# A change to a kernel

A Trainium2 kernel in raw Bass. Each change is traced through the code before it is run; then its result is given, and at the end why.

## The inputs

From the reference program:

~~~python
D_MODEL = 1024
BATCH = 1
SEQ = 512
DEPTH = 1
EPS = 1e-6
ATTN_GROUPS = ((128, 1), (512, 4), (2048, 16))
N_GROUPS = 3
HEADS_PER_GROUP = 8
HEAD_DIM = 64
ATTN_WIDTH = HEADS_PER_GROUP * HEAD_DIM
N_ATTN_HEADS = N_GROUPS * HEADS_PER_GROUP
ATTN_QKV_COLS = N_GROUPS * 3 * ATTN_WIDTH
NUM_BUCKETS = 32
REL_MAX_DISTANCE = 1024
NEG_INF = -1e30
HG_HEADS = 8
HG_DK = D_MODEL // HG_HEADS
HG_DV = D_MODEL // HG_HEADS
HG_WIDTH = HG_HEADS * HG_DV
HG_CHUNK = 32
SPLIT_SIZES = (ATTN_QKV_COLS, ATTN_WIDTH, HG_WIDTH, HG_WIDTH, HG_WIDTH, HG_WIDTH, HG_WIDTH, D_MODEL, D_MODEL)
IN_COLS = ATTN_QKV_COLS + ATTN_WIDTH + 5 * HG_WIDTH + 2 * D_MODEL
DEPTH_2 = 2
GRID_W = 64
CTX_LEN = 256
ROPE_BASE = 10000.0
Q_BLOCK = 128
MLA_HEADS = D_MODEL // 128
MLA_NOPE = 64
MLA_ROPE = 32
MLA_QK = MLA_NOPE + MLA_ROPE
MLA_V = 64
Q_LORA = 3 * D_MODEL // 8
KV_LORA = D_MODEL // 4
MLA_IN = Q_LORA + KV_LORA + MLA_ROPE
CONV_CH = D_MODEL // 2
CONV_K = 31
EVEN_IN = MLA_IN + 2 * CONV_CH
def setup_inputs(seed=0):
    out = dict(first_inputs(seed))
    for name, value in second_inputs(seed + 1).items():
        if name != "x":
            out[name + "_2"] = value
    return out
def setup_inputs(seed=0):
    import zlib
    import numpy as np
    out = dict(_drawn_inputs(seed))
    spreads = {}
    factors = {'norm_w': 3.387,
     'q_norm_w': 8.0,
     'k_norm_w': 8.0,
     'rel_bias': 3.243,
     'lb_fwd': 2.718,
     'lb_bwd': 2.696,
     'hg_norm_w': 6.39,
     'ada_b_2': 3.071,
     'norm1_g_2': 4.514,
     'norm2_g_2': 3.748,
     'mla_q_norm_2': 8.0,
     'mla_w_uq_2': 3.321,
     'mla_kv_norm_2': 8.0,
     'mla_q_g_2': 8.0,
     'mla_k_g_2': 8.0,
     'cv_dw_b_2': 8.0,
     'cv_ln_g_2': 6.342,
     'cv_ln_b_2': 27.902,
     'rw_w2_2': 7.208,
     'rw_a2_2': 3.444,
     'rw_k_k_2': 200.0,
     'rw_k_a_2': 30.043,
     'rw_r_k_2': 3.926,
     'rw_gn_g_2': 64.0,
     'rw_gn_b_2': 200.0,
     'na_q_g_2': 21.482,
     'na_k_g_2': 22.069,
     'na_rpb_2': 25.338,
     'rw_a0_2': 3.941}
    for name, (base, spread) in spreads.items():
        noise = np.random.default_rng([zlib.crc32(name.encode()), seed]).standard_normal(out[name].shape)
        drawn = base * np.exp(spread * noise) if base else spread * noise
        out[name] = jnp.asarray(drawn.astype(out[name].dtype))
    for name, factor in factors.items():
        out[name] = (out[name] * factor).astype(out[name].dtype)
    return out
~~~

## The kernel

This version passes the check below. Parts that the changes do not touch are left out, as marked.

~~~python
from contextlib import ExitStack, contextmanager
import math
import numpy as np
import concourse.bass as bass
from concourse import mybir
F32 = mybir.dt.float32
I32 = mybir.dt.int32
U32 = mybir.dt.uint32
ALU = mybir.AluOpType
ACT = mybir.ActivationFunctionType
AX = mybir.AxisListType
P = 128
D = 1024
KT = D // P
SEQ = 512
CTX = 256
NT = SEQ // P
NC = CTX // P
NX = NT + NC
ALLTOK = SEQ + CTX
# ... lines 21 to 23 left out
BANK = 512
GROUPS = ((128, 1), (512, 4), (2048, 16))
NG = len(GROUPS)
AH = 8
# ... lines 28 to 42 left out
MH, NOPE, ROPE, MV = 8, 64, 32, 64
# ... lines 44 to 46 left out
CONV_CH, CONV_K = D // 2, 31
GRID_W = 64
RH, RN = 8, 64
RD = RH * RN
LORA = 64
RW_IN = 3 * RD + 4 * LORA + 128
NA_H, NA_D, WIN_H, WIN_W = 8, 64, 8, 16
NE = 16
CAP_X = 2 * SEQ // NE
CAP_C = 2 * CTX // NE
class Signal:
    def __init__(self, nc, name):
        self.sem = nc.alloc_semaphore(name)
        self.n = 0
    def one(self):
        self.n += 1
        return 1
    def sixteen(self):
        self.n += 16
        return 16
class Core:
# ... lines 68 to 70 left out
        self.step = Signal(nc, f"step_done_{side}")
        self.landed = Signal(nc, f"data_landed_{side}")
        self.stored = Signal(nc, f"data_stored_{side}")
        self.filled = Signal(nc, f"bank_filled_{side}")
# ... lines 75 to 81 left out
        self.ring = None
        self.bank = banks
        self.emptied_by = []
        self.names = 0
    def settle(self, eng):
        eng.wait_ge(self.step.sem, self.step.n)
        eng.wait_ge(self.landed.sem, self.landed.n)
        eng.wait_ge(self.stored.sem, self.stored.n)
        eng.wait_ge(self.filled.sem, self.filled.n)
        eng.wait_ge(self.emptied_v.sem, self.emptied_v.n)
        eng.wait_ge(self.emptied_s.sem, self.emptied_s.n)
    def load(self, dst, src):
        q = self.nc.sync
        q.wait_ge(self.step.sem, self.step.n)
        q.wait_ge(self.stored.sem, self.stored.n)
        q.wait_ge(self.filled.sem, self.filled.n)
        q.wait_ge(self.emptied_v.sem, self.emptied_v.n)
        q.wait_ge(self.emptied_s.sem, self.emptied_s.n)
        q.dma_start(dst, src, allow_slow_non_contiguous=True).then_inc(self.landed.sem, self.landed.sixteen())
    def store(self, dst, src):
        q = self.nc.sync
        q.wait_ge(self.step.sem, self.step.n)
        q.wait_ge(self.landed.sem, self.landed.n)
        q.wait_ge(self.emptied_v.sem, self.emptied_v.n)
        q.wait_ge(self.emptied_s.sem, self.emptied_s.n)
        q.dma_start(dst, src, allow_slow_non_contiguous=True).then_inc(self.stored.sem, self.stored.sixteen())
    @contextmanager
    def scope(self):
        with ExitStack() as es:
            def sb(name, shape, dt=F32, side=None):
                self.names += 1
                return es.enter_context(self.nc.sbuf_tensor(f"{name}_{self.side[0]}{self.names}", list(shape), dt,
                                                            side=side or self.side))
            yield sb
    def begin(self, banks):
        self.settle(self.nc.tensor)
        self.bank = banks
# ... lines 119 to 122 left out
        for eng in (nc.sync, nc.vector, nc.scalar):
# ... lines 124 to 127 left out
        for eng in (nc.sync, nc.tensor, nc.vector, nc.scalar):
# ... lines 129 to 146 left out
    return bass.AP(ap.tensor, ap.offset, [list(x) for x in ap.ap] + [[0, n]])
# ... lines 148 to 150 left out
def dram(ap, offset, pattern):
    return bass.AP(ap.tensor, ap.offset + offset, [list(x) for x in pattern])
# ... lines 153 to 156 left out
def products(core, n, fill, take, who=None, chunks=0, load=None, last_of=None, first_of=None, ready=False, early=()):
    who = who or (lambda i: "v")
    nc = core.nc
    sp, pe, dve, act = nc.sync, nc.tensor, nc.vector, nc.scalar
# ... lines 161 to 171 left out
    for c, (slot, sem, count) in enumerate(early):
        arrived[first_of(c)] = (sem, count)
        core.slot_free[slot] = f0 + last_of(c) + 1
    for c in range(len(early), chunks):
        slot = core.chunk % 2
        if core.slot_free[slot]:
            sp.wait_ge(core.filled.sem, core.slot_free[slot])
        for ins in load(sp, c, core.ring[slot]):
            ins.then_inc(core.weights[slot].sem, core.weights[slot].sixteen())
        arrived[first_of(c)] = (core.weights[slot].sem, core.weights[slot].n)
        core.slot_free[slot] = f0 + last_of(c) + 1
# ... lines 183 to 189 left out
    for i in range(n):
# ... lines 191 to 194 left out
        fill(pe, i, core.bank[(g0 + i) % nb]).then_inc(core.filled.sem, core.filled.one())
    for i in range(n):
        if who(i) == "v":
            dve.wait_ge(core.filled.sem, f0 + i + 1)
            take(dve, i, core.bank[(g0 + i) % nb]).then_inc(core.emptied_v.sem, core.emptied_v.one())
    for i in range(n):
        if who(i) == "s":
            act.wait_ge(core.filled.sem, f0 + i + 1)
            take(act, i, core.bank[(g0 + i) % nb]).then_inc(core.emptied_s.sem, core.emptied_s.one())
def copy(core, eng, dst, src):
    if eng is core.nc.scalar:
        return eng.activation(dst, src, ACT.Copy)
    return eng.tensor_copy(dst, src)
def turns(i):
    return "v" if i % 2 == 0 else "s"
def weight_load(slot, src, kt, c0, n):
    cols = src.shape[-1]
    return lambda sp: sp.dma_start(slot, dram(src, c0, [[cols, P], [P * cols, kt], [1, n]]))
def rows_of_tile(x):
    return math.prod(x.shape[1:])
def prefetch(core, kt, w, c0, ncols):
    sp, width = core.nc.sync, core.ring[0].shape[2]
    early = []
    for c in range(min(2, -(-ncols // width))):
        slot, n = core.chunk % 2, min(width, ncols - c * width)
        if core.slot_free[slot]:
            sp.wait_ge(core.filled.sem, core.slot_free[slot])
        landed = core.weights[slot]
        weight_load(core.ring[slot][:, :kt, :n], w, kt, c0 + c * width, n)(sp).then_inc(landed.sem, landed.sixteen())
        early.append((slot, landed.sem, landed.n))
        core.chunk += 1
    return early
def dense(core, xT, kt, tokens, w, c0, ncols, take, transposed=False, who=None, width=512, ready=True, tiles=None,
# ... lines 228 to 246 left out
    at, ring = core.chunk - len(early), core.ring
# ... lines 248 to 263 left out
    def load(sp, c, slot):
        n = min(width, ncols - c * width)
        return [weight_load(slot[:, :kt, :n], w, kt, c0 + c * width, n)(sp)]
    products(core, len(groups), fill, taken, who or turns, chunks, load,
             lambda c: last[c], lambda c: first[c], ready, early)
def transposes(core, jobs, ident, scale=None):
# ... lines 270 to 286 left out
def rstd_of(core, ss, n, eps):
    dve, act = core.nc.vector, core.nc.scalar
    step, landed, stored = core.step, core.landed, core.stored
# ... lines 290 to 295 left out
def rms_tokens(core, sb, x, out, nt, n, eps=EPS):
    dve, act = core.nc.vector, core.nc.scalar
    step, landed, stored = core.step, core.landed, core.stored
# ... lines 299 to 307 left out
def rms_heads(core, x, heads, n, gain, scale=1.0):
    dve, act = core.nc.vector, core.nc.scalar
    step, landed, stored = core.step, core.landed, core.stored
# ... lines 311 to 326 left out
def softmax_rows(core, s, rows, n, neg_max, den):
    dve, act = core.nc.vector, core.nc.scalar
    step, landed, stored = core.step, core.landed, core.stored
# ... lines 330 to 348 left out
BIAS_AT = ((0, 384, 1), (384, 256, STRIDE), (640, 256, STRIDE))
# ... lines 350 to 416 left out
def first_norm(core, I, C, X, x_landed, h, hT):
    nc = core.nc
    dve, act = nc.vector, nc.scalar
    step = core.step
    with core.scope() as sb:
# ... lines 422 to 436 left out
        core.nc.tensor.wait_ge(core.landed.sem, core.landed.n)
# ... lines 438 to 447 left out
def first_attention(core, I, C, X, x_landed, hT, ya, scratch):
    nc = core.nc
    dve, act = nc.vector, nc.scalar
    step, landed, stored = core.step, core.landed, core.stored
    NQ = NT * AH
    PAIRS = AH // 2
    with core.scope() as lasting:
# ... lines 455 to 458 left out
        with core.scope() as sb:
            qkT = sb("qkT", [P, NG, 2, PAIRS, SEQ])
            v = sb("v", [P, NG * NT + 1, AW])
            bias = sb("bias", [P, AH, SEQ])
            gain = sb("gain", [P, NG, HD])
            def bias_rows():
                with core.scope() as sb2:
# ... lines 466 to 476 left out
                    def fill(pe, g, bank):
                        at, n, _ = BIAS_AT[g]
                        return pe.matmul(bank[:AH, :n], table[:, g * AH:(g + 1) * AH], onehot[:, at:at + n],
                                         start=True, stop=True)
                    def take(eng, g, bank):
                        at, n, _ = BIAS_AT[g]
# ... lines 483 to 488 left out
            def bias_tiles():
                sp = nc.sync
                sp.wait_ge(stored.sem, stored.n)
                for g in range(NG):
                    at, n, _ = BIAS_AT[g]
                    cols = COLS[g]
                    c0 = at + n // 2 - (P // 2 if g == 0 else 0) - (P - 1)
                    sp.dma_start(bias[:, :, cols], dram(scratch, c0, [[1, P], [REL_N, AH],
                                                                      [1, cols.stop - cols.start]])) \
                        .then_inc(bias_landed.sem, bias_landed.sixteen())
            with core.weight_ring(512):
# ... lines 500 to 502 left out
                with core.scope() as sb2:
# ... lines 504 to 523 left out
                    def turn(u):
                        g, j = units[u]
                        if j:
                            transpose_tokens(core, x[u % 2], qkT[:, g, j], NT, C["ident"])
                            return
                        def fill(pe, i, bank):
                            for t in range(NT):
                                ins = pe.matmul(bank[:, t * P:t * P + P], x[u % 2][:, t, i * P:i * P + P],
                                                flip[:, :], start=True, stop=True)
                            return ins
                        products(core, PAIRS, fill, lambda e, i, bank: copy(core, e, qkT[:, g, j, i, :], bank[:, :]),
                                 turns)
# ... lines 536 to 556 left out
def attention_heads(core, flip, sb, qkT, v, bias, top, den, u):
# ... lines 558 to 570 left out
    def blocks(t):
        a, b, _ = keys(t)
# ... lines 573 to 587 left out
    def scores_dve(h):
        if h >= 2:
            dve.wait_ge(t_filled.sem, (h - 1) * NT)
        for t in range(NT):
            n = h * NT + t
            a, b, _ = keys(t)
# ... lines 594 to 603 left out
    def exp_act(h):
        act.wait_ge(max_ready.sem, h + 1)
        for t in range(NT):
            a, b, _ = keys(t)
# ... lines 608 to 624 left out
    def turned(eng, h, t):
# ... lines 626 to 635 left out
    def turned_dve(h):
        for t in (0, 2):
# ... lines 638 to 640 left out
            turned(dve, h, t).then_inc(t_taken_v.sem, t_taken_v.one())
    def turned_act(h):
        for t in (1, 3):
# ... lines 644 to 646 left out
            turned(act, h, t).then_inc(t_taken_s.sem, t_taken_s.one())
# ... lines 648 to 668 left out
    for eng in (pe, dve, act):
# ... lines 670 to 683 left out
    for eng in (pe, dve, act, nc.sync):
# ... lines 685 to 687 left out
def merge_groups(core, I, C, flip, sb, hT, top, den, u, ya):
    nc = core.nc
    dve, act = nc.vector, nc.scalar
    step = core.step
    PAIRS = AH // 2
    oT = sb("attendedT", [P, PAIRS, SEQ])
    gate = sb("gateT", [P, PAIRS, SEQ])
# ... lines 695 to 711 left out
    with core.weight_ring(512):
# ... lines 713 to 743 left out
        dve.tensor_tensor(oT[:, :, :], oT[:, :, :], gate[:, :, :], ALU.mult).then_inc(step.sem, step.one())
        dense(core, oT, AW // P, SEQ, I["w_proj_a"], 0, D,
              lambda e, tt, col, n, ps: copy(core, e, ya[:, tt, col:col + n], ps), ready=False)
def log_decays(core, I, hT, bounds, z, k, d):
    nc = core.nc
    dve, act = nc.vector, nc.scalar
    step = core.step
    W = core.ring[0].shape[2]
# ... lines 752 to 766 left out
    step = core.step
# ... lines 768 to 788 left out
def gated_recurrence(core, I, C, hT, oT, spare):
    nc = core.nc
    pe, dve, act = nc.tensor, nc.vector, nc.scalar
    step = core.step
    CH = GLA_CHUNK
    NCH = SEQ // CH
# ... lines 795 to 927 left out
def first_block(core, I, C, X, x_landed, scratch, spill, mod_dram):
    nc = core.nc
    dve, act = nc.vector, nc.scalar
    step, landed, stored = core.step, core.landed, core.stored
    with core.scope() as sb:
# ... lines 933 to 938 left out
        with core.scope() as sb2:
            oT = sb2("recurrentT", [P, HH, SEQ])
            with core.beside(6) as other:
                weave(gated_recurrence(core, I, C, hT, oT, X[:, NT:NX, :].rearrange("p t (a b) -> p (t a) b", b=HB * P)),
                      modulation(other, I, C, mod_dram))
            core.load(X[:, NT:NX, :], I["ctx_2"][0].rearrange("(t p) d -> p t d", p=P))
            with core.weight_ring(512):
                with core.scope() as sb3:
# ... lines 947 to 964 left out
                    dense(core, hT, KT, SEQ, I["w_in"], OFF_GB, D,
                          lambda e, ct, t0, n, ps: e.activation(gb[:, ct, t0:t0 + n], ps, ACT.Silu),
                          transposed=True, who=lambda i: "s")
                    core.settle(dve)
                    dve.tensor_tensor(oT[:, :, :], oT[:, :, :], gb[:, :, :], ALU.mult).then_inc(step.sem, step.one())
                with core.scope() as sb3:
                    ya = sb3("attention_out", [P, NT, D])
                    yb = sb3("recurrence_out", [P, NT, D])
                    core.load(ya[:, :, :], spill)
                    dense(core, oT, HH, SEQ, I["w_proj_b"], 0, D,
                          lambda e, tt, col, n, ps: copy(core, e, yb[:, tt, col:col + n], ps), ready=False)
                    g = sb3("gate", [P, NT, D])
                    for off, y in ((OFF_ZGA, ya), (OFF_ZGB, yb)):
                        dense(core, hT, KT, SEQ, I["w_in"], off, D,
                              lambda e, tt, col, n, ps: e.activation(g[:, tt, col:col + n], ps, ACT.Sigmoid),
                              who=lambda i: "s")
                        core.settle(dve)
                        dve.tensor_tensor(y[:, :, :], y[:, :, :], g[:, :, :], ALU.mult).then_inc(step.sem, step.one())
                    dve.wait_ge(step.sem, step.n)
                    dve.tensor_tensor(ya[:, :, :], ya[:, :, :], yb[:, :, :], ALU.add).then_inc(step.sem, step.one())
                    transpose_tokens(core, ya, oT, NT, C["ident"])
                dense(core, oT, KT, SEQ, I["w_out"], 0, D,
                      lambda e, tt, col, n, ps: e.tensor_tensor(X[:, tt, col:col + n], X[:, tt, col:col + n],
                                                                ps, ALU.add), who=lambda i: "v", ready=False)
SH1, SC1, G1, SH2, SC2, G2 = range(6)
MOD = 6 * D
def modulation(core, I, C, mod_dram):
# ... lines 992 to 1005 stand in the diff
        act.activation(rows[:, :], rows[:, :], ACT.Silu).then_inc(step.sem, step.one())
        transposes(core, [(cT[:, :], [rows[:, :]])], C["ident"])
# ... lines 1008 to 1042 stand in the diff
def modulation_columns(core, C, mod_dram, layer, cols):
    with core.scope() as sb:
        rows = sb("mod_rows", [2 * 6 * KT, P])
        core.load(rows[:, :], mod_dram[layer].rearrange("w (j p) -> (w j) p", p=P))
        transposes(core, [(cols, [rows[:, :]])], C["ident"])
def norm_scales(core, cols, norm_g, layer, sc, scale):
    dve = core.nc.vector
    step, landed, stored = core.step, core.landed, core.stored
    with core.scope() as sb:
        g = sb("norm_gain", [P, KT])
        load_columns(core, g[:, :], norm_g, layer * D, KT)
        core.settle(dve)
        dve.tensor_scalar(scale, cols[:, :, sc, :], 1.0, None, ALU.add).then_inc(step.sem, step.one())
        dve.wait_ge(step.sem, step.n)
        dve.tensor_tensor(scale, scale, mid(g[:, :], 2), ALU.mult).then_inc(step.sem, step.one())
def modulated(core, xn, hT, scale, cols, sh, ident, nx=NX):
    jobs = []
    for k in range(KT):
        jobs.append((k, 0, 0, NT))
        if nx > NT:
            jobs.append((k, 1, NT, NX))
    def fill(pe, i, bank):
        k, w, a, b = jobs[i]
        for t in range(a, b):
            ins = pe.transpose(bank[:, (t - a) * P:(t - a) * P + P], xn[:, t, k * P:k * P + P], ident[:, :])
# ... lines 1068 to 1073 left out
def gated_output(core, catT, w, X, mod_dram, layer, tokens):
    dve = core.nc.vector
    step, landed, stored = core.step, core.landed, core.stored
    nt = tokens // P
    with core.scope() as sb:
        y = sb("mixed", [P, nt, D])
        g = sb("gate_rows", [P, 2, D])
        for which in range(2):
            load_rows(core, g[:, which, :], mod_dram, (layer * 2 + which) * MOD + G1 * D, D)
# ... lines 1083 to 1088 left out
def route(core, I, C, X, layer, nx, cols, sel_dram, xs):
    nc = core.nc
    dve, act = nc.vector, nc.scalar
    step, landed, stored = core.step, core.landed, core.stored
    parts = [(0, 0, NT, CAP_X)] + ([(1, NT, NX, CAP_C)] if nx > NT else [])
    with core.scope() as sb:
        xn = sb("normed", [P, nx, D])
        scale = sb("scale", [P, 2, KT])
        rms_tokens(core, sb, X, xn, nx, D)
        norm_scales(core, cols, I["norm2_g_2"], layer, SC2, scale[:, :, :])
        logits = sb("affinity", [P, nx, NE])
        with core.scope() as sb2:
            hT = sb2("hT", [P, KT, nx * P])
            router = sb2("router", [P, KT, NE])
            core.load(router[:, :, :], I["moe_router_2"][layer].rearrange("(k p) e -> p k e", p=P))
            modulated(core, xn, hT, scale, cols, SH2, C["ident"], nx)
            def fill(pe, t, bank):
                for k in range(KT):
                    ins = pe.matmul(bank[:, :NE], hT[:, k, t * P:t * P + P], router[:, k, :],
# ... lines 1108 to 1114 left out
        dve.tensor_tensor(logits[:, :, :], logits[:, :, :], bc(top[:, :], NE), ALU.subtract).then_inc(step.sem, step.one())
# ... lines 1116 to 1122 left out
        dve.tensor_tensor(logits[:, :, :], logits[:, :, :], bc(top[:, :], NE), ALU.mult).then_inc(step.sem, step.one())
# ... lines 1124 to 1127 left out
        gates = sb("gates", [NE, CAP_X + CAP_C])
        index = sb("index", [NE, CAP_X + CAP_C], U32)
        number = sb("number", [NE, CAP_X + CAP_C])
        off = 0
        for w, a, b, cap in parts:
            part = aff[:, a * P:b * P]
            for r in range(off, off + cap, 8):
                core.settle(dve)
                dve.max(gates[:, r:r + 8], part).then_inc(step.sem, step.one())
                dve.wait_ge(step.sem, step.n)
                dve.max_index(index[:, r:r + 8], gates[:, r:r + 8], part).then_inc(step.sem, step.one())
                dve.wait_ge(step.sem, step.n)
                dve.match_replace(part, gates[:, r:r + 8], part, -1.0).then_inc(step.sem, step.one())
            dve.wait_ge(step.sem, step.n)
            dve.tensor_copy(number[:, off:off + cap], index[:, off:off + cap]).then_inc(step.sem, step.one())
# ... lines 1143 to 1145 left out
        with core.scope() as sb2:
# ... lines 1147 to 1149 left out
            for w, a, b, cap in parts:
                with core.scope() as sb3:
# ... lines 1152 to 1158 left out
                    per = n // BANK
# ... lines 1160 to 1173 left out
def experts(core, I, C, X, layer, nx, mod_dram, sel_dram, xs, sums):
    nc = core.nc
    with_ctx = nx > NT
    S = CAP_X + (CAP_C if with_ctx else 0)
    RING = 6
    HALF = D // 2
    sem = [Signal(nc, f"expert_weights_{layer}_{r}") for r in range(RING)]
    hid_filled, silu_done, hid_done = (Signal(nc, f"{n}_{layer}") for n in ("hidden_filled", "silu_done", "hidden_done"))
    out_filled, out_taken = (Signal(nc, f"{n}_{layer}") for n in ("out_filled", "out_taken"))
    scattered_x, scattered_c = (Signal(nc, f"{n}_{layer}") for n in ("rows_added", "context_rows_added"))
    with core.scope() as sb:
        ring = [sb("expert_weights", [P, KT, HALF]) for _ in range(RING)]
        hid = sb("hidden", [P, 2, KT, S])
        act_out = sb("silu", [P, 3, S])
        ys = sb("outputs", [CAP_X, 2, D])
        ysc = sb("context_outputs", [CAP_C, 2, D])
        g2 = sb("gate_rows", [S, D])
        gate = sb("gates", [S, NE])
        num = sb("numbers", [CAP_X, 2, NE])
        idx = sb("row_numbers", [CAP_X, 2, NE], U32)
        for w in range(2 if with_ctx else 1):
# ... lines 1195 to 1199 left out
            nc.vector.tensor_copy(idx[0:cap, w, :], num[0:cap, w, :]).then_inc(core.step.sem, core.step.one())
        names = ("moe_w1_2", "moe_w3_2")
        plan = [(names[m % 2], m // 2) for m in range(4)] + [("moe_w2_2", m) for m in range(2)]
        GRP = 8
        with nc.Block() as block:
            @block.sync
            def _(sp):
                core.settle(sp)
                for n in range(6 * NE):
                    e, m = n // 6, n % 6
                    if n >= RING:
                        if m < 4:
                            sp.wait_ge(hid_filled.sem, (e - 1) * GRP + (m // 2 + 1) * 4)
                        else:
                            sp.wait_ge(out_filled.sem, (e - 1) * 2 + m - 3)
                    name, h = plan[m]
                    src = I[name][layer, e]
                    eng_ins = sp.dma_start(ring[n % RING][:, :, :], dram(src, h * HALF, [[D, P], [P * D, KT], [1, HALF]]))
                    eng_ins.then_inc(sem[n % RING].sem, sem[n % RING].sixteen())
            def landed(pe, e, m):
# ... lines 1220 to 1222 left out
            def _(pe):
                core.settle(pe)
                def hidden(e):
                    for f in range(GRP):
                        h, g = f // 4, e * GRP + f
                        if f % 4 == 0:
                            landed(pe, e, 2 * h)
                            landed(pe, e, 2 * h + 1)
                        if g >= 3:
                            pe.wait_ge(hid_done.sem, g - 2)
                        bank = core.bank[g % 3]
                        for m in range(2):
                            w = ring[(e * 6 + 2 * h + m) % RING]
                            for k in range(KT):
                                ins = pe.matmul(bank[:, m * 256:m * 256 + S], w[:, k, (f % 4) * P:(f % 4) * P + P],
                                                xs[:, k, e, 0:S], start=k == 0, stop=k == KT - 1)
                        ins.then_inc(hid_filled.sem, hid_filled.one())
                def output(e):
                    pe.wait_ge(hid_done.sem, (e + 1) * GRP)
                    for h in range(2):
                        landed(pe, e, 4 + h)
                        g = 2 * e + h
                        if g >= 2:
                            pe.wait_ge(out_taken.sem, g - 1)
                        w = ring[(e * 6 + 4 + h) % RING]
                        for f in range(KT):
                            ins = pe.matmul(core.bank[3 + h][:S, :], hid[:, e % 2, f, :], w[:, f, :],
                                            start=f == 0, stop=f == KT - 1)
                        ins.then_inc(out_filled.sem, out_filled.one())
                for e in range(NE):
                    hidden(e)
                    output(e)
            @block.scalar
            def _(act):
                core.settle(act)
                for g in range(NE * GRP):
                    act.wait_ge(hid_filled.sem, g + 1)
                    if g >= 3:
                        act.wait_ge(hid_done.sem, g - 2)
                    act.activation(act_out[:, g % 3, :], core.bank[g % 3][:, 0:S], ACT.Silu).then_inc(silu_done.sem, silu_done.one())
            @block.vector
            def _(dve):
                core.settle(dve)
                def hidden(e):
                    for f in range(GRP):
                        g = e * GRP + f
                        if e >= 2 and f == 0:
                            dve.wait_ge(out_filled.sem, 2 * (e - 1))
                        dve.wait_ge(silu_done.sem, g + 1)
                        dve.tensor_tensor(hid[:, e % 2, f, :], act_out[:, g % 3, :],
                                                      core.bank[g % 3][:, 256:256 + S], ALU.mult).then_inc(hid_done.sem, hid_done.one())
                def output(e):
                    if e >= 2:
                        dve.wait_ge(scattered_x.sem, 16 * (e - 1))
                        if with_ctx:
                            dve.wait_ge(scattered_c.sem, 16 * (e - 1))
                    for h in range(2):
                        s = slice(h * HALF, h * HALF + HALF)
                        bank = core.bank[3 + h]
                        dve.wait_ge(out_filled.sem, 2 * e + h + 1)
                        ins = dve.scalar_tensor_tensor(out=ys[:, e % 2, s], in0=bank[0:CAP_X, :],
                                                       scalar=gate[0:CAP_X, e:e + 1], in1=g2[0:CAP_X, s],
                                                       op0=ALU.mult, op1=ALU.mult)
                        if with_ctx:
                            ins = dve.scalar_tensor_tensor(out=ysc[:, e % 2, s], in0=bank[CAP_X:S, :],
                                                           scalar=gate[CAP_X:S, e:e + 1], in1=g2[CAP_X:S, s],
                                                           op0=ALU.mult, op1=ALU.mult)
                        ins.then_inc(out_taken.sem, out_taken.one())
                for e in range(NE):
                    hidden(e)
                    output(e)
            @block.gpsimd
            def _(pool):
                core.settle(pool)
                for e in range(NE):
                    pool.wait_ge(out_taken.sem, 2 * e + 2)
                    if e:
                        pool.wait_ge(scattered_x.sem, 16 * e)
                    pool.indirect_dma_start(
                        out=sums[0], out_offset=bass.IndirectOffsetOnAxis(ap=idx[0:CAP_X, 0, e:e + 1], axis=0),
                        in_=ys[:, e % 2, :], in_offset=None, compute_op=ALU.add) \
                        .then_inc(scattered_x.sem, scattered_x.sixteen())
                    if with_ctx:
                        if e:
                            pool.wait_ge(scattered_c.sem, 16 * e)
                        pool.indirect_dma_start(
                            out=sums[1], out_offset=bass.IndirectOffsetOnAxis(ap=idx[0:CAP_C, 1, e:e + 1], axis=0),
                            in_=ysc[:, e % 2, :], in_offset=None, compute_op=ALU.add) \
                            .then_inc(scattered_c.sem, scattered_c.sixteen())
        for eng in (nc.sync, nc.vector):
            eng.wait_ge(scattered_x.sem, scattered_x.n)
            eng.wait_ge(scattered_c.sem, scattered_c.n)
# ... lines 1315 to 1320 stand in the diff
        core.store(sums[1].rearrange("(t p) d -> p t d", p=P), X[:, NT:nx, :])
    with core.scope() as sb:
        xs = sb("expert_tokensT", [P, KT, NE, CAP_X + (CAP_C if nx > NT else 0)])
        with core.scope() as sb2:
# ... lines 1325 to 1331 stand in the diff
    step, landed, stored = core.step, core.landed, core.stored
    CT = CONV_CH // P
    PAD = (CONV_K - 1) // 2
    AT_C = SEQ + 2 * PAD
    WIDE = AT_C + CTX + 2 * PAD
    OUT = AT_C + CTX
    SPANS = ((0, 0, SEQ), (AT_C, SEQ, CTX))
    with core.scope() as sb:
        conv = sb("convolved", [P, CT, OUT])
        taps = sb("taps", [P, CT, CONV_K])
        cols = sb("ln_and_bias", [P, 3, CT])
        for j, name in enumerate(("cv_dw_b_2", "cv_ln_g_2", "cv_ln_b_2")):
            load_columns(core, cols[:, j, :], I[name], 0, CT)
        with core.scope() as sb2:
            rows = sb2("tap_rows", [CONV_K, CONV_CH])
            core.load(rows[:, :], I["cv_dw_w_2"][0])
            transposes(core, [(taps[:, :, :].rearrange("p c k -> p (c k)"),
                               [rows[:, c * P:c * P + P] for c in range(CT)])], C["ident"])
            h = sb2("padded", [P, CT, WIDE])
            gate = sb2("gate", [P, CT, ALLTOK])
            core.settle(dve)
            dve.memset(h[:, :, :], 0.0).then_inc(step.sem, step.one())
            def take(e, ct, t0, n, ps):
                if ct < CT:
                    at = PAD + (0 if t0 == 0 else AT_C)
                    return copy(core, e, h[:, ct, at:at + n], ps)
                return e.activation(gate[:, ct - CT, t0:t0 + n], ps, ACT.Sigmoid)
# ... lines 1359 to 1361 left out
            for a, b, n in SPANS:
                s = h[:, :, a + PAD:a + PAD + n]
                core.settle(dve)
                dve.tensor_tensor(s, s, gate[:, :, b:b + n], ALU.mult).then_inc(step.sem, step.one())
# ... lines 1366 to 1378 left out
        with core.scope() as sb2:
# ... lines 1380 to 1383 left out
            def total(src):
                def fill(pe, i, bank):
                    a, _, n = SPANS[i]
# ... lines 1387 to 1402 left out
            for c in range(CT):
                for a, b, n in SPANS:
                    act.wait_ge(step.sem, step.n)
                    act.activation(outT[:, c, b:b + n], conv[:, c, a:a + n], ACT.Silu,
                                    scale=cols[:, 1, c:c + 1], bias=cols[:, 2, c:c + 1]).then_inc(step.sem, step.one())
def rope(core, sb, x, tables):
    dve = core.nc.vector
    step, landed, stored = core.step, core.landed, core.stored
    half, q = ROPE // 2, ROPE // 4
    turned = sb("turned", [P, MH, ROPE])
    for t in range(NT):
# ... lines 1414 to 1423 left out
        dve.tensor_tensor(xt, xt, turned[:, :, :], ALU.add).then_inc(step.sem, step.one())
def latent_attention(core, I, C, um, outT):
    nc = core.nc
    dve, act = nc.vector, nc.scalar
    step, landed, stored = core.step, core.landed, core.stored
# ... lines 1429 to 1530 left out
RCT = RD // P
# ... lines 1532 to 1537 left out
NCH = P // CH
def at_tile(t):
    return t * P if t < NT else CTX_AT + (t - NT) * P
def rwkv_inputs(core, I, C, hT, U):
    nc = core.nc
    dve, act = nc.vector, nc.scalar
    step, landed, stored = core.step, core.landed, core.stored
    with core.scope() as sb:
        wide = sb("padded", [P, U_TILES, U_WIDE + 2])
        taps = sb("taps", [P, U_TILES, SHIFT_K])
        rows = sb("tap_rows", [SHIFT_K, RW_IN])
# ... lines 1549 to 1573 left out
SHIFT_K = 3
# ... lines 1575 to 1577 left out
        dst, lhs, rhs, add = jobs[i // 2]
# ... lines 1579 to 1583 left out
        dst, lhs, rhs, add = jobs[i // 2]
# ... lines 1585 to 1592 left out
def grams(core, jobs):
    def fill(pe, i, bank):
        lhs, rhs, _ = jobs[i // 2]
# ... lines 1596 to 1608 left out
def rwkv_direction(core, d, C, U, kkT, vnat, ups, cols, consts, mats, Y):
    nc = core.nc
    dve, act = nc.vector, nc.scalar
    step, landed, stored = core.step, core.landed, core.stored
    w2, a2, w0, a0c = ups
    col = cols
    masks, tri, one_pair = consts
    L, Wc, Wx, Wi, A, kf, bn, kn, S, edge, B, Q, R, Lo, N2, two = mats
# ... lines 1617 to 1624 left out
    dve.memset(S[:, 0], 0.0).then_inc(step.sem, step.one())
    for rnd, tt in enumerate(([4, 5, 0, 1, 2, 3], [5, 4, 3, 2, 1, 0])[d]):
# ... lines 1627 to 1695 left out
        dve.tensor_tensor(Q, B, mid(C["ident"][:, :], RH), ALU.add).then_inc(step.sem, step.one())
# ... lines 1697 to 1740 left out
        if rnd:
            core.settle(dve)
            dve.tensor_copy(S[:, 0], S[:, NCH]).then_inc(step.sem, step.one())
# ... lines 1744 to 1786 left out
def rwkv(core, I, C, U, room, Y, Y_b):
    nc = core.nc
    dve, act = nc.vector, nc.scalar
    step, landed, stored = core.step, core.landed, core.stored
    with core.scope() as sb:
        kkT = sb("kkT", [P, RCT, U_WIDE])
        vnat = sb("values", [P, NX, RD])
        w2 = sb("decay_up", [P, RD])
# ... lines 1795 to 1815 left out
        dve.tensor_tensor(one_pair[:, 0, :, :], mid(C["ident"][:, 0:RN], RCT),
                           mid(C["ident"][:, RN:P], RCT), ALU.add).then_inc(step.sem, step.one())
# ... lines 1818 to 1840 left out
        with core.scope() as sb2:
            lines = []
            with core.beside() as beside:
                for d, line in enumerate((core, beside)):
# ... lines 1845 to 1847 left out
                    S = sb2("states", [P, NCH + 1, RCT, RN])
                    edge = sb2("chunk_decay", [P, NCH, RCT])
                    B, Q, R = (room[:, 2 * i + d, :].rearrange("p (m n) -> p m n", n=P) for i in range(3))
# ... lines 1851 to 1857 left out
        with core.scope() as sb2:
            stat = sb2("statistic", [P, RCT, SEQ])
            sq = sb2("squares", [P, RCT, SEQ])
            g2 = sb2("gate_up", [P, RD])
# ... lines 1862 to 1882 left out
def neighbourhood(core, I, C, hT, outT):
    nc = core.nc
    dve, act = nc.vector, nc.scalar
    step, landed, stored = core.step, core.landed, core.stored
    W = NA_H * NA_D
    SPAN = 14
    with core.scope() as sb:
# ... lines 1890 to 1909 left out
        bias = sb("bias", [P, SPAN, GRID_W])
# ... lines 1911 to 1914 left out
        for h in range(NA_H):
# ... lines 1916 to 1918 left out
            dve.tensor_tensor(bias[:, :, :], bias[:, :, :], mid(window[:, :], SPAN), ALU.add).then_inc(step.sem, step.one())
# ... lines 1920 to 1970 left out
def program(nc, I, out):
    core = Core(nc, [nc.alloc_psum_tensor(f"bank{i}", [P, BANK], F32) for i in range(8)])
    core.other = Core(nc, [], "right")
    mod_dram = nc.dram_tensor("modulation", (2, 2, MOD), F32).ap()
    sel_dram = nc.dram_tensor("selection", (4, NE * CAP_X), F32).ap()
    bias_dram = nc.dram_tensor("bias_of_distance", (AH, REL_N), F32).ap()
    spill = nc.dram_tensor("rows_spilled", (P, NX, D), F32).ap()
    ident = nc.alloc_sbuf_tensor("identity", [P, P], F32)
    ones = nc.alloc_sbuf_tensor("ones", [P, 2, P], F32)
    X = nc.alloc_sbuf_tensor("rows", [P, NX, D], F32)
    C = {"ident": ident, "ones": ones}
    x_landed = [Signal(nc, f"rows_landed_{t}") for t in range(NT)]
    for t in range(NT):
        nc.sync.dma_start(X[:, t, :], I["x"][0, t * P:t * P + P, :]).then_inc(x_landed[t].sem, x_landed[t].sixteen())
# ... lines 1985 to 1987 left out
    sums = [nc.dram_tensor(name, (rows, D), F32).ap() for name, rows in (("row_sums", SEQ), ("context_sums", CTX))]
# ... lines 1989 to 2000 left out
    arrays, I = {}, {}
# ... lines 2002 to 2007 left out
        I[name] = nc.dram_tensor(f"in_{name}", a.shape, mybir.dt.from_np(a.dtype), kind="ExternalInput").ap()
# ... lines 2009 to 2012 left out
~~~

## The check

Each version is built for the chip and then run in the instruction-level simulator with its race detector on. The run must end, and the outputs must be finite and agree with the reference within bounds. A version can fail by a data race, a semaphore race, a deadlock, NaN or inf, wrong values, a read of memory that it has not written, or a refusal by the build. The simulator fills memory that was never written with NaN and refuses most reads of bytes that still belong to an earlier tile.

## Change 1, to the kernel above

~~~diff
--- before.py
+++ after.py
@@ -992,14 +992,16 @@
     nc = core.nc
     sp, pe, dve, act = nc.sync, nc.tensor, nc.vector, nc.scalar
     step, filled, emptied, landed = core.step, core.filled, core.emptied_v, core.weights
-    W = BANK // 2
+    TILES, STRIP, DEEP = 4, P // 4, 1
+    W = TILES * BANK
     per = MOD // W
+    turns_of_block = KT // DEEP
+    blocks = 2 * per
     with core.scope() as sb:
         rows = sb("conditions", [2 * KT, P])
         cT = sb("conditionsT", [P, 2 * KT])
-        slot = [sb("ada_weights", [P, KT, W]) for _ in range(2)]
-        bias = sb("ada_bias", [2, 2, W])
-        mod = sb("mod", [2, 2, W])
+        slot = [sb("ada_weights", [P, DEEP, W]) for _ in range(2)]
+        mod = sb("bias_then_mod", [P, 2, BANK])
         core.load(rows[0:KT, :], I["c_2"].rearrange("b (k p) -> (b k) p", p=P))
         core.load(rows[KT:2 * KT, :], I["c_ctx_2"].rearrange("(k p) -> k p", p=P))
         core.settle(act)
@@ -1008,35 +1010,54 @@
         cv = cT[:, :].rearrange("p (w k) -> p k w", w=2)
         core.settle(pe)
         core.settle(dve)
-        at_f, at_e = filled.n, emptied.n
+        core.settle(sp)
+        at_e = emptied.n
+        used = Signal(nc, "modulation_weights_used")
+        biases = [Signal(nc, f"modulation_bias_landed_{i}") for i in range(2)]
         kept = [Signal(nc, f"modulation_kept_{i}") for i in range(2)]
         def load(i):
+            block, part = i // turns_of_block, i % turns_of_block
             if i >= 2:
-                sp.wait_ge(emptied.sem, at_e + i - 1)
-            weight_load(slot[i % 2][:, :, :], I["ada_w_2"][i // per], KT, i % per * W, W)(sp) \
+                sp.wait_ge(used.sem, i - 1)
+            sp.dma_start(slot[i % 2][:, :, :],
+                         dram(I["ada_w_2"][block // per], part * DEEP * P * MOD + block % per * W,
+                              [[MOD, P], [P * MOD, DEEP], [1, W]])) \
                 .then_inc(landed[i % 2].sem, landed[i % 2].sixteen())
-            sp.dma_start(bias[:, i % 2, :], dram(I["ada_b_2"], i * W, [[0, 2], [1, W]])) \
-                .then_inc(landed[i % 2].sem, landed[i % 2].sixteen())
+            if part == 0:
+                if block >= 2:
+                    sp.wait_ge(kept[block % 2].sem, kept[block % 2].n)
+                for q in range(TILES):
+                    sp.dma_start(mod[q * STRIP:q * STRIP + 2, block % 2, :],
+                                 dram(I["ada_b_2"], block * W + q * BANK, [[0, 2], [1, BANK]])) \
+                        .then_inc(biases[block % 2].sem, biases[block % 2].sixteen())
         load(0)
         load(1)
-        for i in range(2 * per):
+        for i in range(blocks * turns_of_block):
             yield True
+            block, part = i // turns_of_block, i % turns_of_block
+            bank = core.bank[block % 2]
             pe.wait_ge(landed[i % 2].sem, landed[i % 2].n)
-            if i >= 2:
-                pe.wait_ge(emptied.sem, at_e + i - 1)
-            for k in range(KT):
-                ins = pe.matmul(core.bank[i % 2][:2, :W], cv[:, k, :], slot[i % 2][:, k, :], start=k == 0, stop=k == KT - 1)
-            ins.then_inc(filled.sem, filled.one())
-            dve.wait_ge(filled.sem, at_f + i + 1)
-            dve.wait_ge(landed[i % 2].sem, landed[i % 2].n)
-            if i >= 2:
-                dve.wait_ge(kept[i % 2].sem, kept[i % 2].n)
-            dve.tensor_tensor(mod[:, i % 2, :], core.bank[i % 2][:2, :W], bias[:, i % 2, :], ALU.add) \
-                .then_inc(emptied.sem, emptied.one())
-            sp.wait_ge(emptied.sem, at_e + i + 1)
-            sp.dma_start(mod_dram[i // per, :, i % per * W:i % per * W + W], mod[:, i % 2, :]) \
-                .then_inc(kept[i % 2].sem, kept[i % 2].sixteen())
-            if i + 2 < 2 * per:
+            if block >= 2 and part == 0:
+                pe.wait_ge(emptied.sem, at_e + TILES * (block - 1))
+            for j in range(DEEP):
+                k = part * DEEP + j
+                for q in range(TILES):
+                    ins = pe.matmul(bank[q * STRIP:q * STRIP + 2, :], cv[:, k, :],
+                                    slot[i % 2][:, j, q * BANK:q * BANK + BANK], start=k == 0, stop=k == KT - 1)
+            ins.then_inc(used.sem, used.one())
+            if part == turns_of_block - 1:
+                dve.wait_ge(used.sem, used.n)
+                dve.wait_ge(biases[block % 2].sem, 16 * TILES * (block // 2 + 1))
+                for q in range(TILES):
+                    mine = slice(q * STRIP, q * STRIP + 2)
+                    dve.tensor_tensor(mod[mine, block % 2, :], bank[mine, :], mod[mine, block % 2, :], ALU.add) \
+                        .then_inc(emptied.sem, emptied.one())
+                sp.wait_ge(emptied.sem, at_e + TILES * (block + 1))
+                for q in range(TILES):
+                    sp.dma_start(mod_dram[block // per, :, block % per * W + q * BANK:block % per * W + (q + 1) * BANK],
+                                 mod[q * STRIP:q * STRIP + 2, block % 2, :]) \
+                        .then_inc(kept[block % 2].sem, kept[block % 2].sixteen())
+            if i + 2 < blocks * turns_of_block:
                 load(i + 2)
         for i in range(2):
             sp.wait_ge(kept[i].sem, kept[i].n)
@@ -1315,6 +1336,145 @@
         if with_ctx:
             core.load(X[:, 0:NT, :], sums[0].rearrange("(t p) d -> p t d", p=P))
             core.load(X[:, NT:nx, :], sums[1].rearrange("(t p) d -> p t d", p=P))
+def experts_in_tiles(core, I, C, layer, mod_dram, sel_dram, xs, sums):
+    nc = core.nc
+    S = CAP_X
+    HALF = D // 2
+    PAIRS = 4
+    ring = []
+    sem = [Signal(nc, f"expert_weights_{layer}_{r}") for r in range(2 * PAIRS)]
+    used = Signal(nc, f"pair_summed_{layer}")
+    silu_done, hid_done = (Signal(nc, f"{n}_{layer}") for n in ("silu_done", "hidden_done"))
+    turned, copied = (Signal(nc, f"{n}_{layer}") for n in ("hidden_turned", "hidden_copied"))
+    out_taken = Signal(nc, f"out_taken_{layer}")
+    scattered = Signal(nc, f"rows_added_{layer}")
+    plan = [("w1", 0), ("w3", 0)]
+    for e in range(NE):
+        plan += ([("w1", e + 1), ("w3", e + 1)] if e + 1 < NE else []) + [("w2", e)]
+    place = {what: i for i, what in enumerate(plan)}
+    names = {"w1": "moe_w1_2", "w3": "moe_w3_2", "w2": "moe_w2_2"}
+    with core.scope() as sb:
+        ring = [sb("expert_weights", [P, KT, HALF]) for _ in range(2 * PAIRS)]
+        silu = sb("silu", [P, 2, HALF])
+        hid = sb("hidden", [P, 2, HALF])
+        hidT = sb("hiddenT", [P, 2, HALF])
+        ys = sb("outputs", [P, 2, HALF])
+        g2 = sb("gate_rows", [P, HALF])
+        gate = sb("gates", [P, NE])
+        num = sb("numbers", [P, NE])
+        idx = sb("row_numbers", [P, NE], U32)
+        for m in range(2):
+            a = m * S
+            core.load(g2[a:a + S, :], dram(mod_dram, layer * 2 * MOD + G2 * D + m * HALF, [[0, S], [1, HALF]]))
+            core.load(gate[a:a + S, :], dram(sel_dram, 2 * NE * CAP_X, [[1, S], [S, NE]]))
+            core.load(num[a:a + S, :], dram(sel_dram, 0, [[1, S], [S, NE]]))
+        core.settle(nc.vector)
+        for m in range(2):
+            nc.vector.tensor_scalar(num[m * S:m * S + S, :], num[m * S:m * S + S, :], 2.0, float(m), ALU.mult, ALU.add) \
+                .then_inc(core.step.sem, core.step.one())
+        nc.vector.wait_ge(core.step.sem, core.step.n)
+        nc.vector.tensor_copy(idx[:, :], num[:, :]).then_inc(core.step.sem, core.step.one())
+        half_rows = sums.rearrange("t (m c) -> (t m) c", m=2)
+        with nc.Block() as block:
+            @block.sync
+            def _(sp):
+                core.settle(sp)
+                for i, (what, e) in enumerate(plan):
+                    if i >= PAIRS:
+                        sp.wait_ge(used.sem, i - PAIRS + 1)
+                    for h in range(2):
+                        r = 2 * (i % PAIRS) + h
+                        sp.dma_start(ring[r][:, :, :], dram(I[names[what]][layer, e], h * HALF,
+                                                            [[D, P], [P * D, KT], [1, HALF]])) \
+                            .then_inc(sem[r].sem, sem[r].sixteen())
+            @block.tensor
+            def _(pe):
+                core.settle(pe)
+                def both(what, e, bank, rows):
+                    i = place[what, e]
+                    for h in range(2):
+                        pe.wait_ge(sem[2 * (i % PAIRS) + h].sem, 16 * (i // PAIRS + 1))
+                    for k in range(KT):
+                        for h in range(2):
+                            ins = pe.matmul(bank[h * S:h * S + S, :], rows(k), ring[2 * (i % PAIRS) + h][:, k, :],
+                                            start=k == 0, stop=k == KT - 1)
+                    ins.then_inc(used.sem, used.one())
+                def hidden(what, e):
+                    if e >= 2:
+                        pe.wait_ge(hid_done.sem, e - 1)
+                    both(what, e, core.bank[("w1", "w3").index(what) * 2 + e % 2], lambda k: xs[:, k, e, 0:S])
+                def turn(e):
+                    pe.wait_ge(hid_done.sem, e + 1)
+                    if e:
+                        pe.wait_ge(copied.sem, e)
+                    for c in range(4):
+                        ins = pe.transpose(core.bank[4][:, c * P:c * P + P], hid[:, e % 2, c * P:c * P + P],
+                                           C["ident"][:, :])
+                    ins.then_inc(turned.sem, turned.one())
+                def output(e):
+                    pe.wait_ge(copied.sem, e + 1)
+                    if e >= 2:
+                        pe.wait_ge(out_taken.sem, e - 1)
+                    both("w2", e, core.bank[5 + e % 2],
+                         lambda f: hidT[:, e % 2, f % 4 * P + f // 4 * S:f % 4 * P + f // 4 * S + S])
+                hidden("w1", 0)
+                hidden("w3", 0)
+                for e in range(NE):
+                    if e + 1 < NE:
+                        hidden("w1", e + 1)
+                    turn(e)
+                    if e + 1 < NE:
+                        hidden("w3", e + 1)
+                    output(e)
+            @block.scalar
+            def _(act):
+                core.settle(act)
+                def gated(e):
+                    act.wait_ge(used.sem, place["w1", e] + 1)
+                    if e >= 2:
+                        act.wait_ge(hid_done.sem, e - 1)
+                    act.activation(silu[:, e % 2, :], core.bank[e % 2][:, :], ACT.Silu).then_inc(silu_done.sem, silu_done.one())
+                gated(0)
+                for e in range(NE):
+                    if e + 1 < NE:
+                        gated(e + 1)
+                    act.wait_ge(turned.sem, e + 1)
+                    if e >= 2:
+                        act.wait_ge(used.sem, place["w2", e - 2] + 1)
+                    act.copy(hidT[:, e % 2, :], core.bank[4][:, :]).then_inc(copied.sem, copied.one())
+            @block.vector
+            def _(dve):
+                core.settle(dve)
+                def hidden(e):
+                    dve.wait_ge(used.sem, place["w3", e] + 1)
+                    dve.wait_ge(silu_done.sem, e + 1)
+                    if e >= 2:
+                        dve.wait_ge(turned.sem, e - 1)
+                    dve.tensor_tensor(hid[:, e % 2, :], silu[:, e % 2, :], core.bank[2 + e % 2][:, :], ALU.mult) \
+                        .then_inc(hid_done.sem, hid_done.one())
+                hidden(0)
+                for e in range(NE):
+                    if e + 1 < NE:
+                        hidden(e + 1)
+                    dve.wait_ge(used.sem, place["w2", e] + 1)
+                    if e >= 2:
+                        dve.wait_ge(scattered.sem, 16 * (e - 1))
+                    dve.scalar_tensor_tensor(out=ys[:, e % 2, :], in0=core.bank[5 + e % 2][:, :], scalar=gate[:, e:e + 1],
+                                             in1=g2[:, :], op0=ALU.mult, op1=ALU.mult) \
+                        .then_inc(out_taken.sem, out_taken.one())
+            @block.gpsimd
+            def _(pool):
+                core.settle(pool)
+                for e in range(NE):
+                    pool.wait_ge(out_taken.sem, e + 1)
+                    if e:
+                        pool.wait_ge(scattered.sem, 16 * e)
+                    pool.indirect_dma_start(
+                        out=half_rows, out_offset=bass.IndirectOffsetOnAxis(ap=idx[:, e:e + 1], axis=0),
+                        in_=ys[:, e % 2, :], in_offset=None, compute_op=ALU.add) \
+                        .then_inc(scattered.sem, scattered.sixteen())
+        for eng in (nc.sync, nc.vector):
+            eng.wait_ge(scattered.sem, scattered.n)
 def feed_forward(core, I, C, X, layer, nx, mod_dram, sel_dram, sums):
     core.store(sums[0].rearrange("(t p) d -> p t d", p=P), X[:, 0:NT, :])
     if nx > NT:
@@ -1325,7 +1485,10 @@
             cols = sb2("mod_columns", [P, 2, 6, KT])
             modulation_columns(core, C, mod_dram, layer, cols[:, :, :, :].rearrange("p w j k -> p (w j k)"))
             route(core, I, C, X, layer, nx, cols, sel_dram, xs)
-        experts(core, I, C, X, layer, nx, mod_dram, sel_dram, xs, sums)
+        if nx > NT:
+            experts(core, I, C, X, layer, nx, mod_dram, sel_dram, xs, sums)
+        else:
+            experts_in_tiles(core, I, C, layer, mod_dram, sel_dram, xs, sums[0])
 def conformer(core, I, C, hT, outT):
     nc = core.nc
     dve, act = nc.vector, nc.scalar
~~~

### Trace

1. Hunks in order.
 - Modulation constants: `W` goes from 256 to 2048, `per` becomes 3, `blocks` 6, `turns_of_block` 8. `slot` becomes two [128, 1, 2048] tiles; `bias` and `mod` merge into `mod` [128, 2, 512].
 - Modulation body: new semaphores `used`, `biases[2]`; `emptied` counts four per block; `filled` is no longer incremented here. Banks are `core.bank[0..1]`, strips at partitions 0, 32, 64, 96.
 - `experts_in_tiles`: eight weight tiles, 15 semaphores, banks 0 to 6, tiles `silu`, `hid`, `hidT`, `ys`, `g2`, `gate`, `num`, `idx`.
 - `feed_forward`: the new function runs when `nx == NT`.

2. Modulation addresses. Trip i has block i//8 and part i%8, 48 trips. Block 0, part 0 reads rows 0..127 and columns 0..2047 of layer 0. Block 2, part 7 starts at row 896, column 4096, and ends at column 6143. Block 3 gives layer 1, column 0. The bias offset at block 3 is 6144, row 1 of `ada_b_2`. The store to `mod_dram[block // per, :, ...]` has shape [2, 512] on both sides. At block 5, q = 3 the columns are 5632..6143. All in range.

3. Weight slots: can load i overwrite a slot in use? `sp.wait_ge(used.sem, i - 1)` means trip i-2 has finished. Load 2 waits for 1, load 47 for 46, and trip i emits the increment before `load(i + 2)`. The matmul waits for `landed[i % 2].n`, at that point counting load i and nothing later on that parity. One DMA per parity is in flight, so no partial sum of two DMAs can satisfy the wait.

4. Accumulation: four groups are open in one bank. Does the start of strip 1 spoil strip 0? The Trainium skill's PSUM page says a first matmul clears bits over the bank in the quadrants it writes, and that groups in different quadrants are independent. Each strip has two rows in its own quadrant. Starts occur only at part 0, stops at part 7, so eight products sum in each strip. All use a full 128-row contraction, hence one row tile; no row-tile conflict arises. The TensorE page lists output starts 0/32/64/96 as column tiles, so 96 is legal there.

5. The increment `ins.then_inc(used.sem, ...)` sits on the q = 3 matmul only. The TensorE page states that matmuls complete in program order, so it covers the other three strips.

6. Bank reuse: block 2, part 0 waits for `at_e + 4`, the four additions of block 0. Block 5 waits for `at_e + 16`, which is blocks 0..3. The vector engine reads a bank only after part 7 has raised `used`, while the next block goes to the other bank. No collision.

7. Bias and result share `mod`. Block 0's bias is issued in `load(0)`, block 1's at trip 6, block 2's at trip 14. Before the last, `kept[0].n` is 64, the four stores of trip 7. The addition waits for `16 * TILES * (block // 2 + 1)`: 64, 64, 128, up to 192 at block 5. Each total requires all four DMAs, and later bias DMAs of that parity come only after the stores landed. The store waits for `at_e + 4 * (block + 1)`. Each addition reads and writes the identical access pattern, with one PSUM input and both starts in the same quadrant. The bias DMA into fresh SBUF follows `core.settle(sp)`. Only the two written rows of each strip are read.

8. Modulation space: slots 2 × 8192 B both before and after; bias plus mod 2 × 2048 B against one tile of 4096 B. Unchanged. Every wait that modulation emits names an increment emitted earlier in the woven stream, so it adds no cycle. The matmuls need only two of the other line's banks.

9. Expert space, per partition: ring 8 × 16384 = 131072; silu, hid, hidT, ys 4 × 4096 = 16384; g2 2048; three small tiles 192; sum 149696. `xs` is 8 × 16 × 64 × 4 = 32768. `X` 24576, identity 512, ones 1024. Total 208576 B. The limit is about 208 KiB, leaving about 4,200 B. Layer 0's passing path needs 201664 B by the same sum. Tiles allocated in the unprinted lines of `program` cannot be added; the printed ones fit, narrowly.

10. Expert plan: w1_0, w3_0, w1_1, w3_1, w2_0, w1_2, w3_2, w2_1, ..., w2_15; 48 pairs. Tensor order is hidden w1_0, w3_0, then w1_1, turn 0, w3_1, output 0, and so on. The turn does not raise `used`, so `used` equals `place + 1` after each pair. Load i waits for `i - 3`, meaning pair i-4 is consumed; load 4 waits for 1, load 47 for 44. Each of eight tiles has its own semaphore, awaited at 16 × (i//4 + 1).

11. Layout: is the transposed hidden matrix matched with w2's rows? Bank partition h·64+s, column c·128+j holds hidden unit h·512+c·128+j. After `turn`, partition j, column c·128+h·64+s holds it. `output` at f takes `f % 4 * P + f // 4 * S`, unit f·128+j, matching row block f of w2. Output partition m·64+s holds column half m. `num` becomes 2t+m, and `half_rows` row 2t+m is exactly that half. Rows within one expert stay distinct because its tokens are distinct. `gate` and `num` put slot s on both halves; which rows of `sel_dram` hold gates is written in lines left out.

12. Buffer reuse, middle trip e = 5. Hidden banks 1 and 3: PE waits `hid_done >= 4`, expert 3 finished, with its silu read included since `hid_done` follows `silu_done`. Silu slot: the same wait. `hid` slot: `turned >= 4`. Bank 4: `copied >= 5`. `hidT` slot: `used >= place["w2", 3] + 1`. Bank 6: `out_taken >= 4`, expert 3. `ys` slot: `scattered >= 64`, experts 0..3. All are the right predecessor.

13. Cycle hunt. Turn 0 needs hidden 0 on the vector engine, which needs w3_0 and silu 0. Copy 0 follows `gated(1)`, needing w1_1, already issued before turn 0. Output 0 needs copy 0 and w2_0, load 4, released by `used` = 1. Vector's hidden 1 needs w3_1 and silu 1, both ahead of output 0. Last trip: turn 15 needs hidden 15, issued ahead of out 14; output 15 needs `out_taken >= 14`. Nothing circular.

14. Pairs in one bank: h = 0 covers partitions 0..63, h = 1 64..127, distinct quadrants, so interleaved starts are independent. The four transposes write disjoint columns and nothing accumulates later. Readers see all 128 partitions written. `act.copy` and `scalar_tensor_tensor` have one PSUM input and start at partition 0 throughout.

15. Scatter: consecutive accumulating DMAs are separated by `scattered >= 16 * e`, as the DMA page requires. `settle(pool)` covers `idx` through `step` and the initial store of sums through `stored`. Afterwards sync waits for 256.

16. Semaphores rise by five net (three in modulation, 15 replacing 13); the total cannot be counted from the printed lines.

17. Weighing: no fault follows from printed lines. The riskiest new access is the bias DMA into the half of `mod` that earlier stores read, closed by `sp.wait_ge(kept[block % 2].sem, kept[block % 2].n)`. Remaining doubts are SBUF's margin of about 4,200 B and the build's acceptance of strips at 96. The forecast is a pass.

Verdict before the run: it passes the check (chance of passing: 77 in 100).

### Result

The version passed the check. It also gave the right result on a Trainium2 chip.

## Why change 1 passed

A near version failed with a semaphore race:

~~~text
SemaphoreRace: DVE (I-3526) waits for semaphore $136 modulation_bias_landed >= 64, which can be met by SP (I-2868) (incremented it to 16), SP (I-2869) (incremented it to 32), SP (I-2870) (incremented it to 48), SP (I-2871) (incremented it to 64) and also by SP (I-3481) (incremented it to 80), SP (I-3482) (incremented it to 96), SP (I-3483) (incremented it to 112), SP (I-3484) (incremented it to 128): on hardware the wait may pass after either.
~~~

From that version to this one:

~~~diff
--- before.py
+++ after.py
@@ -1014,5 +1014,5 @@
         at_e = emptied.n
         used = Signal(nc, "modulation_weights_used")
-        biases = Signal(nc, "modulation_bias_landed")
+        biases = [Signal(nc, f"modulation_bias_landed_{i}") for i in range(2)]
         kept = [Signal(nc, f"modulation_kept_{i}") for i in range(2)]
         def load(i):
@@ -1030,5 +1030,5 @@
                     sp.dma_start(mod[q * STRIP:q * STRIP + 2, block % 2, :],
                                  dram(I["ada_b_2"], block * W + q * BANK, [[0, 2], [1, BANK]])) \
-                        .then_inc(biases.sem, biases.sixteen())
+                        .then_inc(biases[block % 2].sem, biases[block % 2].sixteen())
         load(0)
         load(1)
@@ -1048,5 +1048,5 @@
             if part == turns_of_block - 1:
                 dve.wait_ge(used.sem, used.n)
-                dve.wait_ge(biases.sem, 16 * TILES * (block + 1))
+                dve.wait_ge(biases[block % 2].sem, 16 * TILES * (block // 2 + 1))
                 for q in range(TILES):
                     mine = slice(q * STRIP, q * STRIP + 2)
~~~

The easiest place to break is the vector engine's wait for a bias. Block 0's biases are issued in `load(0)`; block 1's come from `load(8)`, emitted at trip 6, before block 0's addition at trip 7. Both sets can be in flight together.

The near version counted both on one `modulation_bias_landed`. Its message shows a wait for 64 that I-2868 to I-2871 can meet and that I-3481 to I-3484 can also meet; likely these are blocks 0 and 1. A count of 64 then did not prove that block 0's four DMAs had landed.

Here `biases[block % 2]` separates the blocks, and `16 * TILES * (block // 2 + 1)` gives 64, 64, 128, 128, 192, 192. Block 2 reuses semaphore 0 only after `sp.wait_ge(kept[block % 2].sem, kept[block % 2].n)`, a wait for 64. Those increments come from block 0's stores, which wait for `emptied`, raised by the additions that follow the vector wait. So no later increment can meet that earlier wait.

The rule is in the Trainium skill's DMA page: DMAs in flight that share a semaphore can fill each other's count, so each in-flight slot needs its own. The message agrees. The near version on a chip is not run.

The trace in hindsight. The forecast was right. Step 7 decided it: it counted 64, 64, 128 up to 192 per parity and tied later bias DMAs of that parity to the landed stores. Step 17 named the `kept` wait as the closing line; that wait both protects the bytes of `mod` and keeps the semaphore counts apart.

Step 11 left the gate rows of `sel_dram` to unprinted lines, step 9 could not add unprinted tiles of `program`, and step 16 could not total the semaphores. The pass settles, for this version, the fit in SBUF, the semaphore count, the gate rows and the strips at partition 96; the separate chip run also gave the right result.

To carry over. When DMAs for alternating buffers are issued ahead of the consumer, check that buffers whose DMAs can be in flight together have their own semaphores, and that the next increment of each is ordered after the previous wait on it or after the increments which that wait counted.
